# A change to a kernel

A Trainium2 kernel in raw Bass. Each change is traced through the code before it is run; then its result is given, and at the end why.

## The inputs

From the reference program:

~~~python
D_MODEL = 1024
BATCH = 1
SEQ = 256
DEPTH = 2
ATTN_WIDTH = D_MODEL // 2
HEAD_DIM = 64
N_ATTN_HEADS = ATTN_WIDTH // HEAD_DIM
DILATED_PATTERNS = ((128, 1), (512, 4), (2048, 16))
REL_BUCKETS = 32
REL_MAX_DISTANCE = 1024
SSM_WIDTH = D_MODEL - ATTN_WIDTH
SSM_GROUP = 16
SSM_GROUPS = SSM_WIDTH // SSM_GROUP
SSM_STATE = 64
STEP_MIN = 1e-3
STEP_MAX = 1e-1
PEER_HEADS = 8
PEER_KEYS = 128
PEER_EXPERTS = PEER_KEYS * PEER_KEYS
PEER_QUERY_DIM = 128
PEER_TOPK = 16
PEER_CHUNK = 128
EPS = 1e-6
NEG_INF = -1e30
kernel_name = "hybrid_dilated_attn_s5_peer_encoder"
_drawn_inputs = setup_inputs
def setup_inputs(seed: int = 0) -> dict:
    key = jax.random.key(seed)
    ks = jax.random.split(key, 24)
    f32 = jnp.float32
    def nrm(k, shape, scale):
        return jax.random.normal(k, shape, f32) * scale
    mix_in = 3 * ATTN_WIDTH + SSM_WIDTH
    ssm_shape = (DEPTH, 2, SSM_GROUPS, SSM_STATE)
    return {
        "x": nrm(ks[0], (BATCH, SEQ, D_MODEL), 1.0),
        "w_in": nrm(ks[1], (DEPTH, D_MODEL, mix_in), D_MODEL ** -0.5),
        "w_out": nrm(ks[2], (DEPTH, D_MODEL, D_MODEL), D_MODEL ** -0.5),
        "rel_bias": nrm(ks[3], (REL_BUCKETS, N_ATTN_HEADS), 0.5),
        "g_attn": 1.0 + nrm(ks[4], (DEPTH, ATTN_WIDTH), 0.05),
        "g_ssm": 1.0 + nrm(ks[5], (DEPTH, SSM_WIDTH), 0.05),
        "norm_mix": 1.0 + nrm(ks[6], (DEPTH, D_MODEL), 0.05),
        "norm_ffn": 1.0 + nrm(ks[7], (DEPTH, D_MODEL), 0.05),
        "lam_re": -0.5 + nrm(ks[8], ssm_shape, 0.01),
        "lam_im": math.pi * jnp.arange(SSM_STATE, dtype=f32) + nrm(ks[9], ssm_shape, 0.01),
        "log_step": jax.random.uniform(ks[10], (DEPTH, 2, SSM_GROUPS), f32,
                                       minval=math.log(STEP_MIN), maxval=math.log(STEP_MAX)),
        "b_re": nrm(ks[11], (DEPTH, 2, SSM_GROUPS, SSM_STATE, SSM_GROUP), (2 * SSM_GROUP) ** -0.5),
        "b_im": nrm(ks[12], (DEPTH, 2, SSM_GROUPS, SSM_STATE, SSM_GROUP), (2 * SSM_GROUP) ** -0.5),
        "c_re": nrm(ks[13], (DEPTH, 2, SSM_GROUPS, SSM_GROUP, SSM_STATE), (2 * SSM_STATE) ** -0.5),
        "c_im": nrm(ks[14], (DEPTH, 2, SSM_GROUPS, SSM_GROUP, SSM_STATE), (2 * SSM_STATE) ** -0.5),
        "d_skip": nrm(ks[15], (DEPTH, SSM_WIDTH), 1.0),
        "w_glu": nrm(ks[16], (DEPTH, SSM_WIDTH, 2 * SSM_WIDTH), SSM_WIDTH ** -0.5),
        "w_query": nrm(ks[17], (DEPTH, D_MODEL, PEER_HEADS * PEER_QUERY_DIM), D_MODEL ** -0.5),
        "sub_keys": nrm(ks[18], (DEPTH, 2, PEER_HEADS, PEER_KEYS, PEER_QUERY_DIM // 2),
                         (PEER_QUERY_DIM // 2) ** -0.5),
        "expert_u": nrm(ks[19], (DEPTH, PEER_EXPERTS, D_MODEL), D_MODEL ** -0.5),
        "expert_v": nrm(ks[20], (DEPTH, PEER_EXPERTS, D_MODEL), PEER_HEADS ** -0.5),
        "norm_final": 1.0 + nrm(ks[21], (D_MODEL,), 0.05),
    }
def setup_inputs(seed=0):
    import zlib
    import numpy as np
    out = dict(_drawn_inputs(seed))
    spreads = {}
    factors = {}
    for name, (base, spread) in spreads.items():
        noise = np.random.default_rng([zlib.crc32(name.encode()), seed]).standard_normal(out[name].shape)
        drawn = base * np.exp(spread * noise) if base else spread * noise
        out[name] = __import__('jax').numpy.asarray(drawn.astype(out[name].dtype))
    for name, factor in factors.items():
        out[name] = (out[name] * factor).astype(out[name].dtype)
    return out
~~~

## The kernel

This version passes the check below. Parts that the changes do not touch are left out, as marked.

~~~python
import concourse.bass as bass
from concourse import mybir
from contextlib import ExitStack
F32 = mybir.dt.float32
F32R = mybir.dt.float32r
U32 = mybir.dt.uint32
ALU = mybir.AluOpType
ACT = mybir.ActivationFunctionType
AX = mybir.AxisListType
P = 128
D = 1024
S = 256
DEPTH = 2
AW = 512
HD = 64
NH = 8
NQ = 4
DC = D // P
TT = S // P
NT = 8
PAIRS = NT // 2
PH = 8
PK = 128
# ... lines 24 to 33 left out
NCONST = 3 * P + 32
TOEP = 2 * S
HEAD_UPS = 6
EARLY = HEAD_UPS * PH
AHEAD = 8
HOT = 4
SLOTS = 6
BATCHES = 4
N_BATCH = S // HOT
EARLY_LD = EARLY // 4
U_LD = EARLY // 4 + (PK - EARLY) // 2
GATE_BANKS = 3
FREE_AHEAD = 3
RAW = AHEAD - FREE_AHEAD
SPLIT = PK - RAW
V_LD = EARLY_LD + (PK - EARLY) // 2
# ... lines 50 to 55 stand in the diff
            norm_final, ssm_par, ssm_b, ssm_c, consts, bucket_rows, out):
    ctx = ExitStack()
    with ctx:
        def sb(name, shape, dt=F32):
            return ctx.enter_context(nc.sbuf_tensor(name, shape, dt))
        def sem(name):
            return ctx.enter_context(nc.semaphore(name))
        cst = sb("cst", [P, NCONST])
        ident, antiident, iota = cst[:, 0:P], cst[:, P:2 * P], cst[:, 2 * P:3 * P]
        steps_ab = cst[:, 3 * P:3 * P + 32]
        iota16 = cst[:, 2 * P:2 * P + TOPK]
        gain = sb("gain", [P, 28])
        g_mix, g_ffn, g_cat, d_skip = gain[:, 0:8], gain[:, 8:16], gain[:, 16:24], gain[:, 24:28]
        tiny = sb("tiny", [P, 4])
        eps_c, half_pi_c, one_c = tiny[:, 0:1], tiny[:, 1:2], tiny[:, 2:3]
        apart = sb("apart", [P, HOT, PK])
# ... lines 72 to 76 left out
        v_hl = [sb(f"v_hl{i}", [P, 2, D], F32R) for i in range(2)]
        w_hl = [sb(f"w_hl{i}", [P, 2, S], F32R) for i in range(2)]
        u_raw = [sb(f"u_raw{i}", [P, DC, P]) for i in range(2)]
        v_raw_all = sb("v_raw", [P, 2 * D])
        v_raw = [v_raw_all[:, i * D:(i + 1) * D] for i in range(2)]
# ... lines 82 to 89 left out
        early_hl = [u_hl[0][:, :, :, :], u_hl[1][:, :, :, :]] + [
            v_hl[i][:, :, :].rearrange("p r (k n) -> p r k n", k=DC) for i in range(2)]
        iota_ps_cols = slice(S, S + PK)
        h_raw = v_hl[1][:, :, :].rearrange("p r n -> p (r n)").bitcast(F32).rearrange("p (k t) -> p k t", k=DC)
        early_raw = [u_raw[i][:, :, :].rearrange("p k n -> p (k n)") for i in range(2)] + v_raw
# ... lines 95 to 101 left out
        xs_f = take(TT * D)
        xs = xs_f.rearrange("p (a n) -> p a n", a=TT)
# ... lines 104 to 112 left out
        bias = bias_f.rearrange("p (h n) -> p h n", h=NH)
# ... lines 114 to 139 left out
        w_out_sb = arena[:, big:big + DC * D].rearrange("p (k n) -> p k n", k=DC)
        xn = arena[:, big + DC * D:big + DC * D + TT * D].rearrange("p (a n) -> p a n", a=TT)
# ... lines 142 to 150 left out
        stat = take(32)
# ... lines 152 to 158 left out
        assert big + DC * D + TT * D >= EARLY * S
# ... lines 160 to 180 left out
        xb = xs
        gfin = arena[:, TT * D:TT * D + D]
# ... lines 183 to 196 left out
        ps = ctx.enter_context(nc.psum_tensor("ps", [P, 8, 512], F32))
        toep_d = nc.dram_tensor("toep_scratch", [NH, TOEP], F32, kind="Internal")
        x_d = nc.dram_tensor("x_scratch", [P, TT * D], F32, kind="Internal")
# ... lines 200 to 210 left out
        s_layer = sem("s_layer")
        s_xsum = sem("s_xsum")
        s_rms = sem("s_rms")
# ... lines 214 to 220 left out
        s_coef = sem("s_coef")
# ... lines 222 to 272 left out
        s_hhi = sem("s_hhi")
        s_hlo = sem("s_hlo")
        s_hot1 = sem("s_hot1")
        s_hot2 = [sem(f"s_hot2_{i}") for i in range(2)]
        s_gated = sem("s_gated")
        s_hot_free = sem("s_hot_free")
        s_gmul = sem("s_gmul")
        s_gates = sem("s_gates")
        s_u_ld = [sem(f"s_u_ld{i}") for i in range(2)]
        s_v_ld = [sem(f"s_v_ld{i}") for i in range(2)]
        s_vu_ld = [sem(f"s_vu_ld{i}") for i in range(2)]
        s_uv_ld = [sem(f"s_uv_ld{i}") for i in range(2)]
        s_u_hi = sem("s_u_hi")
        s_v_hi = sem("s_v_hi")
        s_u_lo = sem("s_u_lo")
        s_v_lo = sem("s_v_lo")
# ... lines 289 to 294 stand in the diff
        s_xback = sem("s_xback")
        s_gfin = sem("s_gfin")
        s_fin = sem("s_fin")
        s_out = sem("s_out")
        block = ctx.enter_context(nc.Block())
        def col(ap, i, n=1):
            return ap[:, bass.ds(i, n)]
        def over(ap, n):
            return ap.unsqueeze(1).broadcast_to([ap.shape[0], n, ap.shape[1]])
        @block.sync
        def _(sp):
            sp.dma_start(par, ssm_par[0:1, :, :, :].rearrange("o p k n -> (o p) k n")).then_inc(s_par, 16)
            sp.dma_start(cst[:, :], consts).then_inc(s_const, 16)
            for a in range(TT):
                sp.dma_start(xs[:, a, :], x[a * P:(a + 1) * P, :]).then_inc(s_xin, 16)
            sp.wait_ge(s_relones, 1)
# ... lines 311 to 319 left out
            def load_w(it, kind, n, signal):
                sp.dma_start(w_slot[:, kind:kind + n, :, :],
                             w_in[bass.ds(it, 1), :, kind * D:(kind + n) * D].rearrange("o p n -> (o p) n")
# ... lines 323 to 332 left out
            def first_load(l, part):
# ... lines 334 to 339 left out
                else:
# ... lines 341 to 343 left out
                    sp.dma_start(bias, overlap).then_inc(s_bias, 16)
# ... lines 345 to 347 left out
            def layer(l, more):
                sp.wait_ge(s_layer, 1 + l)
                with sp.Fori(0, NQ - 1) as q:
# ... lines 351 to 367 left out
                for j in range(2):
                    sp.dma_start(w_out_sb[:, 4 * j:4 * j + 4, :],
                                 w_out[bass.ds(l, 1), :, 4 * j * D:(4 * j + 4) * D].rearrange("o p n -> (o p) n")
                                 .rearrange("p (k n) -> p k n", k=4)).then_inc(s_wout[j], 16)
                def first_u(k):
                    sp.dma_start(early_raw[k], expert_u[bass.ds(l * PK + k, 1), :, :]
# ... lines 374 to 392 left out
                def next_v(c, s):
                    sp.wait_ge(s_v_lo, l * PK + c - 1)
                    load_v(l, c, v_raw[s], s_v_ld[s])
                def early_v(c, k):
                    load_v(l, c, early_raw[k], s_vu_ld[k] if k < 2 else s_v_ld[k - 2])
                def early_u(c, k):
                    sp.dma_start(early_raw[k], expert_u[bass.ds(l * PK + c, 1), :, :]
# ... lines 400 to 408 left out
                with sp.Fori(0, PH // 2 - 1) as hp:
# ... lines 410 to 413 left out
                for c in range(EARLY, EARLY + FREE_AHEAD + 2):
                    sp.wait_ge(s_u_lo, l * SPLIT + c - (3 if c < EARLY + 2 else 1))
                    load_u(l, c, c % 2)
                    if c == EARLY + 1:
                        sp.wait_ge(s_u_mm, 2 + l * PK + EARLY)
                        sp.dma_start(h_raw, hT).then_inc(s_hraw, 16)
                for c in range(EARLY + FREE_AHEAD + 2, EARLY + AHEAD):
                    sp.wait_ge(s_u_mm, 2 + l * PK + c - 1)
                    load_u(l, c, c % 2)
                for s in range(2):
                    sp.wait_ge(s_u_mm, 2 + l * PK + EARLY + AHEAD - 1 + s)
                    early_v(s, s)
                sp.wait_ge(s_hot_free, 4 + (l + 1) * N_BATCH)
                early_v(2, 2)
                early_v(3, 3)
                with sp.Fori(0, EARLY // 4 - 1) as i:
                    for k in range(4):
                        sp.wait_ge(s_v_lo, l * PK + i * 4 + k + 1)
                        early_v(i * 4 + k + 4, k)
                for s in range(2):
                    sp.wait_ge(s_v_lo, l * PK + EARLY - 3 + s)
                    load_u(l, EARLY + AHEAD + s, s)
                for s in range(2):
                    next_v(EARLY + s, s)
                sp.wait_ge(s_wt, l * PK + PAR_READ)
                load_par(l + 1 if more else l)
                for j in range(8):
                    next_v(EARLY + j + 2, j % 2)
                    if j % 2:
                        next_u(WIDE_AT + 2 + j // 2, j // 2 % 2)
                    if j == 0:
                        sp.wait_ge(s_wt, l * PK + EARLY)
                        sp.dma_start(xs_f, x_d.ap()).then_inc(s_xback, 16)
                    elif more and j < 5:
                        if j == 1:
                            sp.wait_ge(s_wt, l * PK + W_READ)
                        first_load(l + 1, j - 1)
                def late_loads(i):
                    for s in range(2):
                        next_v(i * 2 + s + WIDE_AT + 2, s)
                        next_u(i * 2 + s + WIDE_AT + WIDE_AHEAD + 2, s)
                late_loads(0)
                sp.wait_ge(s_wt, l * PK + RAW_READ)
                load_c(l + 1 if more else l, raw_at)
                with sp.Fori(0, (WIDE - WIDE_AHEAD - 2) // 2 - 1) as i:
# ... lines 459 to 464 stand in the diff
                first_load(0, part)
# ... lines 466 to 476 stand in the diff
            pe.wait_ge(s_rel, 32)
            pe.matmul(ps[0:NH, 0, :], rel_sb, rows_sb, start=True, stop=True).then_inc(s_toep_mm, 1)
            AHEAD_BANK = (6, 6, 7, 7, 4, 4, 5, 5)
            AHEAD_HALF = (0, 1, 0, 1, 0, 1, 0, 1)
            def transposes(src, a, sem_done):
                for c in range(DC):
                    m = pe.transpose(ps[:, 2 * a + c // 4, (c % 4) * P:(c % 4 + 1) * P],
                                     src[:, a, c * P:(c + 1) * P], ident)
                    if c % 4 == 3:
                        m.then_inc(sem_done, 1)
            def keep_busy(n, bank):
                for _ in range(n):
                    pe.matmul(ps[:, bank, 0:S], ident, cst[:, 0:S], start=True, stop=True)
            with pe.Fori(0, DEPTH) as l:
                pe.wait_ge(s_toep_sb, 1)
                keep_busy(10, 7)
                for a in range(TT):
                    pe.wait_ge(s_xn, 4 * l + a + 1)
                    transposes(xn, a, s_tr)
# ... lines 496 to 610 left out
                def glu(a, ks, last=False):
# ... lines 612 to 616 left out
                    if last:
# ... lines 618 to 676 left out
                transposes(xn, 0, s_tr)
# ... lines 678 to 689 left out
                transposes(xn, 1, s_tr)
                def up(c, hl, bank, o):
# ... lines 692 to 697 left out
                    m.then_inc(s_u_mm, 1)
                def up_wide(c, hl, bank):
# ... lines 700 to 709 left out
                    high(DC - 1).then_inc(s_u_mm, 1)
# ... lines 711 to 713 left out
                def raw_chunk(n):
                    j, k = divmod(n, DC)
                    j += FREE_AHEAD
                    if k == 0:
                        pe.wait_ge(s_u_ld[j % 2], 16 * (l * U_LD + EARLY_LD + j // 2 + 1))
                        if j == FREE_AHEAD:
                            pe.wait_ge(s_hraw, 16 * (l + 1))
                        if j == 4:
                            pe.wait_ge(s_gelu, 2 + l * PK + EARLY)
                    o = AHEAD_HALF[j] * S
                    m = pe.matmul(ps[:, AHEAD_BANK[j], o:o + S], u_raw[j % 2][:, k, :], h_raw[:, k, :],
                                  start=(k == 0), stop=(k == DC - 1))
                    if k == DC - 1:
                        m.then_inc(s_u_mm, 1)
                def up_ahead(c, j, hl):
                    up(c, hl, AHEAD_BANK[j], AHEAD_HALF[j] * S)
                def down(c, s, first=False, last=False):
                    n = l * PK + c
                    pe.wait_ge(s_v_lo, n + 1)
                    pe.wait_ge(s_wt, n + 1)
                    terms = ((0, 0), (0, 1), (1, 0))
                    for a in range(TT):
                        for j, (wp, vp) in enumerate(terms):
                            for half in range(2):
# ... lines 738 to 743 stand in the diff
                    for k in range(DC):
                        m = pe.matmul(ps[:, 6, 0:S], wq_slot[s][:, k, :], hT[:, k, :],
                                      start=(k == 0), stop=(k == DC - 1))
                    m.then_inc(s_q, 1)
                def head_scores(h, s):
                    ih = l * PH + h
                    pe.wait_ge(s_qh, ih + 1)
                    pe.wait_ge(s_sc_sb, 1 + ih)
                    for half in range(2):
                        for a in range(TT):
                            m = pe.matmul(ps[:, half, a * PK:(a + 1) * PK],
                                          qh[half * 64:half * 64 + 64, a * P:(a + 1) * P],
                                          key_slot[half * 64:half * 64 + 64, s, :], start=True, stop=True)
                    m.then_inc(s_sc, 1)
                def head(h, s, following, nth):
                    for j in range(HEAD_UPS):
                        up_early(h * HEAD_UPS + j, (s * HEAD_UPS + j) % 4)
                        if following and j == 2:
                            query(h + 1, 1 - s, nth)
# ... lines 763 to 767 left out
                with pe.Fori(0, PH // 2 - 1) as hp:
# ... lines 769 to 772 left out
                up_ahead(EARLY, 0, early_hl[0])
                up_ahead(EARLY + 1, 1, early_hl[1])
# ... lines 775 to 777 left out
                        m = pe.transpose(ps[:, 2 + k // 2, (k % 2) * S + a * P:(k % 2) * S + (a + 1) * P],
                                         sel[:, k, a, :, :].rearrange("p h j -> p (h j)"), ident)
                m.then_inc(s_seltr, 1)
                up_ahead(EARLY + 2, 2, early_hl[2])
                pe.wait_ge(s_selT, l + 1)
                chunk = 0
                for t in range(N_BATCH):
                    b, batch = t % BATCHES, l * N_BATCH + t
                    pe.wait_ge(s_gates, batch + 2)
                    pe.wait_ge(s_gated, batch + 1)
                    pe.wait_ge(s_hot2[t % 2], l * (N_BATCH // 2) + t // 2 + 1)
                    for j in range(HOT):
                        m = pe.matmul(ps[:, t % GATE_BANKS, j * P:(j + 1) * P], hot2[t % BATCHES][:, j, :].bitcast(F32),
                                      hot1[b][:, j, :], start=True, stop=True)
                    m.then_inc(s_hot_free, 1)
                    if t % 5 < 4 and chunk < RAW * DC:
# ... lines 794 to 799 stand in the diff
                    for s in range(2):
                        down(i * 2 + s + 2, s)
                for j in range(AHEAD):
                    c = EARLY + j
                    down(c, j % 2)
                    if j % 2:
                        pe.wait_ge(s_gelu, 2 + l * PK + c + 1)
                        up_wide(WIDE_AT + j // 2, early_hl[j // 2 % 2], AHEAD_BANK[j])
                with pe.Fori(0, (WIDE - WIDE_AHEAD) // 4) as i:
                    for j in range(4):
                        c = i * 4 + j + WIDE_AT
                        down(c, j % 2)
                        pe.wait_ge(s_pre_late, l * WIDE + i * 4 + j + 1)
                        up_wide(c + WIDE_AHEAD, early_hl[j % 2], AHEAD_BANK[2 * j])
                for c in range(PK - WIDE_AHEAD, PK):
                    down(c, c % 2, last=(c == PK - 1))
        @block.scalar
        def _(act):
# ... lines 818 to 827 left out
            def step_powers(l):
                act.wait_ge(s_p2, l + 1)
                act.activation(sm[:, 3, :], sm[:, 2, :], ACT.Exp)
                act.activation(sm[:, 9, :], sm[:, 7, :], ACT.Sin, scale=TWO_PI_BELOW)
                act.activation(sm[:, 8, :], sm[:, 7, :], ACT.Abs)
                act.drain()
                act.activation(sm[:, 10, :], sm[:, 8, :], ACT.Sin, scale=-TWO_PI_BELOW, bias=half_pi_c)\
# ... lines 835 to 842 left out
            def squares(src, n, j, scratch):
                return act.activation(scratch[:, 0:n], src, ACT.Square, accum_out=stat[:, j:j + 1])
            with act.Fori(0, DEPTH) as l:
                table_of(ACT.Sqrt)
                for a in range(TT):
                    act.wait_ge(s_xsum, l * TT + a + 1)
                    act.wait_ge(s_xin, 16 * (a + 1))
                    squares(xs[:, a, :], D, a, turn_f)
                    act.drain()
                    act.activation(stat[:, 2 + a:3 + a], stat[:, a:a + 1], ACT.Sqrt, bias=eps_c,
                                   scale=1.0 / D).then_inc(s_rms, 1)
                table_of(ACT.Sin)
                def angles(g):
# ... lines 856 to 859 left out
                    act.activation(tab[:, 0, tiles, :], tab[:, 0, tiles, :], ACT.Sin, scale=TWO_PI_BELOW)
                    act.activation(tab[:, 1, tiles, :], tab[:, 1, tiles, :], ACT.Sin, scale=-TWO_PI_BELOW,
                                   bias=half_pi_c).then_inc(s_tab, 1)
# ... lines 863 to 869 left out
                def copy_qk(q):
                    act.wait_ge(s_proj, 3 + 3 * (l * NQ + q) + 2)
                    act.activation(qT, ps[:, 1, 0:S], ACT.Copy, scale=HD ** -0.5)
# ... lines 873 to 878 left out
                def exps(q, head):
                    act.wait_ge(s_max, (l * NQ + q) * 2 + head + 1)
                    for a in range(TT):
                        s = 2 * head + a
                        m = act.activation(probs[:, s, :], ps[:, SCORE_BANK[head], a * S:(a + 1) * S], ACT.Exp,
                                           bias=stat[:, 8 + s:9 + s], accum_out=stat[:, 12 + s:13 + s])
# ... lines 885 to 901 left out
                for q in range(NQ):
                    more = q + 1 < NQ
                    angles(q * PAIRS + 3)
                    if more:
# ... lines 906 to 910 left out
                    if more:
                        angles(q * PAIRS + 4)
                    copy_probs(q, 0)
                    if more:
# ... lines 915 to 917 left out
                    if more:
# ... lines 919 to 925 left out
                act.activation(stat[:, 20:22], stat[:, 16:18], ACT.Sqrt, bias=eps_c, scale=1.0 / AW)\
                    .then_inc(s_rms, 1)
# ... lines 928 to 932 left out
                table_of(ACT.Sqrt)
# ... lines 934 to 937 left out
                act.activation(stat[:, 22:24], stat[:, 18:20], ACT.Sqrt, bias=eps_c, scale=1.0 / AW)\
                    .then_inc(s_rms, 1)
                def high_u(c, s, nth):
                    act.wait_ge(s_u_ld[s], 16 * (l * U_LD + nth + 1))
                    act.wait_ge(s_u_mm, 2 + l * PK + c - 1)
                    act.activation(u_hl[s][:, 0, :, :], u_raw[s][:, :, :], ACT.Copy).then_inc(s_u_hi, 1)
                def high_early(c, k, nth, free=True):
                    if k < 2:
                        act.wait_ge(s_u_ld[k], 16 * (l * U_LD + nth + 1))
                    else:
                        act.wait_ge(s_uv_ld[k - 2], 16 * (l * EARLY_LD + nth + 1))
                    if free:
                        act.wait_ge(s_u_mm, 2 + l * PK + c - 3)
                    act.activation(early_hl[k][:, 0, :, :], early_raw[k].rearrange("p (k n) -> p k n", k=DC),
                                   ACT.Copy).then_inc(s_u_hi, 1)
                def high_ahead(j):
                    act.wait_ge(s_u_ld[j % 2], 16 * (l * U_LD + EARLY_LD + j // 2 + 1))
                    act.wait_ge(s_u_mm, 2 + l * PK + EARLY + j - 3)
                    act.activation(early_hl[j % 4][:, 0, :, :], u_raw[j % 2][:, :, :], ACT.Copy).then_inc(s_u_hi, 1)
                act.wait_ge(s_u_mm, 2 + l * PK)
                high_early(0, 0, 0, False)
                high_early(1, 1, 0, False)
                table_of(ACT.Sqrt)
                for a in range(TT):
                    act.wait_ge(s_x1, TT * l + a + 1)
                    squares(xs[:, a, :], D, a, probs_f)
                    act.drain()
                    act.activation(stat[:, 2 + a:3 + a], stat[:, a:a + 1], ACT.Sqrt, bias=eps_c,
                                   scale=1.0 / D).then_inc(s_rms, 1)
# ... lines 967 to 969 left out
                def high_v(c, s, raw, signal, nth):
                    act.wait_ge(signal, 16 * nth)
                    act.wait_ge(s_v_mm, 2 + l * PK + c - 1)
                    act.activation(v_hl[s][:, 0, :], raw, ACT.Copy).then_inc(s_v_hi, 1)
                def gelu_early(c, s):
                    act.drain()
                    act.wait_ge(s_u_mm, 2 + l * PK + c + 1)
# ... lines 977 to 979 left out
                def gelu(c, j):
                    n = l * PK + c
                    if j % 2 == 0:
                        act.wait_ge(s_u_mm, 2 + n + 2)
# ... lines 984 to 995 left out
                def head(h, s, following, nth, last=False):
                    for j in range(HEAD_UPS):
                        c, k = h * HEAD_UPS + j, s * HEAD_UPS + j
                        if not last or j < HEAD_UPS - 3:
                            high_early(c + 3, (k + 3) % 4, nth + (k + 3) // 4)
# ... lines 1001 to 1011 left out
                with act.Fori(0, PH // 2 - 1) as hp:
                    head(hp * 2, 0, True, hp * 3)
                    head(hp * 2 + 1, 1, True, hp * 3)
                head(PH - 2, 0, True, 3 * PH // 2 - 3)
                head(PH - 1, 1, False, 3 * PH // 2 - 3, last=True)
                act.wait_ge(s_topd, l + 1)
                act.activation(sel[:, 2, :, :, :], sel[:, 2, :, :, :], ACT.Exp).then_inc(s_gexp, 1)
                act.wait_ge(s_seltr, l + 1)
                act.activation(ps[:, 3, iota_ps_cols], iota, ACT.Copy)
                act.activation(sel_T[:, 0:2, :], ps[:, 2, :].rearrange("p (k t) -> p k t", k=2), ACT.Copy)
                act.activation(sel_T[:, 2, :], ps[:, 3, 0:S], ACT.Copy).then_inc(s_selT, 1)
                def hot_squares(t):
                    if t > 1:
                        act.wait_ge(s_hot2[1], l * (N_BATCH // 2) + t // 2)
                    for j in range(HOT):
                        o = t * HOT + j
                        act.activation(apart[:, j, :], iota, ACT.Square, scale=-1.0, bias=sel_T[:, 1, o:o + 1])
                def hot_second(t):
                    act.drain()
# ... lines 1031 to 1036 stand in the diff
                hot_squares(3)
                for t in range(N_BATCH):
                    if t % 2 == 0 and t + 3 < N_BATCH:
                        hot_second(t + 3)
                    if t % 2 and t + 4 < N_BATCH:
                        hot_squares(t + 4)
                    if t == 0:
                        act.wait_ge(s_hraw, 16 * (l + 1))
                    act.wait_ge(s_gmul, l * N_BATCH + t + 1)
# ... lines 1046 to 1059 stand in the diff
                def late_v(c, s, nth):
                    high_v(c, s, v_raw[s], s_v_ld[s], l * V_LD + EARLY_LD + nth + 1)
                for j in range(AHEAD):
                    if j % 2 == 0:
                        gelu(EARLY + j, j)
                        gelu(EARLY + j + 1, j + 1)
                    late_v(EARLY + j, j % 2, j // 2)
                    if j % 2:
                        high_u(WIDE_AT + j // 2, j // 2 % 2, EARLY_LD + AHEAD // 2 + j // 4)
                    if j == 0:
                        act.wait_ge(s_wt, l * PK + PAR_READ)
                        step_sizes(l + 1)
                    if j == 3:
                        step_powers(l + 1)
                    if j >= AHEAD - 2:
                        gelu_wide(j - AHEAD + 2, j % 2)
                with act.Fori(0, (WIDE - WIDE_AHEAD) // 4) as i:
                    for j in range(4):
                        late_v(i * 4 + j + WIDE_AT, j % 2, i * 2 + j // 2 + AHEAD // 2)
                        high_u(i * 4 + j + WIDE_AT + WIDE_AHEAD, j % 2,
                               i * 2 + j // 2 + EARLY_LD + (AHEAD + WIDE_AHEAD) // 2)
                        gelu_wide(i * 4 + j + 2, j % 2)
                for j in range(WIDE_AHEAD):
                    n = WIDE - WIDE_AHEAD + j
                    late_v(WIDE_AT + n, j % 2, AHEAD // 2 + n // 2)
# ... lines 1085 to 1097 stand in the diff
            dve.memset(fence[:, :], 0.0)
            dve.memset(eps_c, EPS)
            dve.memset(one_c, 1.0)
            dve.memset(half_pi_c, HALF_PI).then_inc(s_memset, 1)
            dve.sem_inc(s_hot_free, 4)
            dve.sem_inc(s_gates, 4)
            for counter in (s_u_mm, s_v_mm, s_gelu, s_pp, s_drive):
                dve.sem_inc(counter, 2)
            for counter in (s_outc, s_outs):
                dve.sem_inc(counter, SLOTS)
            dve.sem_inc(s_proj, 3)
            dve.sem_inc(s_xsum, TT)
            dve.sem_inc(s_y, 4)
            dve.sem_inc(s_bu, NT)
            for counter in (s_layer, s_qk_sb, s_v_sb, s_attn, s_pT, s_pv, s_ysum, s_yT,
                            s_ptr, s_sc, s_sc_sb, s_sc_used):
                dve.sem_inc(counter, 1)
            def tt(o, a, b, op):
                return dve.tensor_tensor(o, a, b, op)
# ... lines 1117 to 1122 left out
            def step_angles(l):
# ... lines 1124 to 1129 left out
                dve.tensor_scalar(whole, turns, ROUND, ROUND, ALU.add, ALU.subtract)
# ... lines 1131 to 1140 left out
            def fine_angles(part):
                if part == 0:
                    dve.drain()
                    dve.tensor_scalar(sm[:, 11, :], sm[:, 6, :], GRID14, GRID14, ALU.add, ALU.subtract)
                    dve.drain()
                    tt(sm[:, 12, :], sm[:, 6, :], sm[:, 11, :], ALU.subtract)
                    dve.drain()
                    tt(angle, wide(11), ab, ALU.mult)
                if part == 1:
                    dve.drain()
                    dve.tensor_scalar(angle_t, angle, ROUND, ROUND, ALU.add, ALU.subtract)
                    dve.drain()
                    tt(angle, angle, angle_t, ALU.subtract)
# ... lines 1154 to 1162 left out
            def coefficients(l, part):
# ... lines 1164 to 1173 left out
                if part == 1:
                    dve.drain()
                    dve.reciprocal(den, den)
# ... lines 1177 to 1183 left out
                if part == 2:
                    dve.drain()
                    tt(f_im, f_im, tmp, ALU.subtract)
# ... lines 1187 to 1191 left out
                    dve.tensor_scalar(nf_im, f_im, -1.0, None, ALU.mult).then_inc(s_coef, 1)
# ... lines 1193 to 1198 left out
            with dve.Fori(0, DEPTH) as l:
                def normed(a, count):
                    dve.wait_ge(s_rms, count)
                    dve.reciprocal(stat[:, 4 + a:5 + a], stat[:, 2 + a:3 + a])
                    dve.drain()
                    dve.tensor_scalar(xn[:, a, :], xs[:, a, :], stat[:, 4 + a:5 + a], None, ALU.mult)\
# ... lines 1205 to 1216 left out
                def block_turns(g):
# ... lines 1218 to 1237 left out
                    dve.tensor_scalar(tab[:, 1, tiles, :], turns_ps, ROUND, ROUND, ALU.add, ALU.subtract)
                    dve.drain()
                    tt(tab[:, 0, tiles, :], turns_ps, tab[:, 1, tiles, :], ALU.subtract).then_inc(s_turns, 1)
# ... lines 1241 to 1260 left out
                def row_max(q, head):
                    dve.wait_ge(s_score, (l * NQ + q) * 2 + head + 1)
                    dve.tensor_reduce(stat[:, 8 + 2 * head:10 + 2 * head],
                                      ps[:, SCORE_BANK[head], :].rearrange("p (a n) -> p a n", a=TT), AX.X, ALU.max,
                                      negate=True).then_inc(s_max, 1)
                def attn_out(q):
                    dve.wait_ge(s_pv, 1 + l * NQ + q + 1)
                    dve.reciprocal(stat[:, 24:28], stat[:, 12:16])
                    dve.drain()
                    for s in range(4):
                        m = dve.tensor_scalar(attn[:, s % 2, (q * 2 + s // 2) * HD:(q * 2 + s // 2 + 1) * HD],
                                              ps[:, 2, s * HD:(s + 1) * HD], stat[:, 24 + s:25 + s], None,
# ... lines 1273 to 1312 left out
                dve.wait_ge(s_rms, 6 * l + 3)
                dve.reciprocal(stat[:, 20:22], stat[:, 20:22])
                dve.drain()
                for a in range(TT):
                    dve.tensor_scalar(mixn[:, a, 0:AW], attn[:, a, :], stat[:, 20 + a:21 + a], None, ALU.mult)\
# ... lines 1318 to 1326 left out
                def add_x(a, half):
                    dve.wait_ge(s_wo, 4 * l + 2 * a + half + 1)
                    o = xs[:, a, half * 512:(half + 1) * 512]
# ... lines 1330 to 1332 left out
                def low_h(a):
                    dve.wait_ge(s_hhi, TT * l + a + 1)
                    cols = slice(a * P, (a + 1) * P)
                    tt(h_hl[:, 1, :, cols], hT[:, :, cols], h_hl[:, 0, :, cols].bitcast(F32), ALU.subtract)\
# ... lines 1337 to 1341 left out
                dve.wait_ge(s_rms, 6 * l + 4)
                dve.reciprocal(stat[:, 22:24], stat[:, 22:24])
                dve.drain()
                for a in range(TT):
                    dve.tensor_scalar(mixn[:, a, AW:D], ssm[:, a, :], stat[:, 22 + a:23 + a], None, ALU.mult)\
# ... lines 1347 to 1373 left out
                with dve.Fori(0, PH) as h:
# ... lines 1375 to 1392 left out
                    tt(sel[:, 2, :, bass.ds(h, 1), :].rearrange("p a o j -> p a (o j)"), top,
                       top[:, :, 0:1].broadcast_to([P, TT, TOPK]), ALU.subtract)
# ... lines 1395 to 1411 left out
                dve.reciprocal(gsum, gsum)
                dve.drain()
                tt(sel[:, 2, :, :, :], sel[:, 2, :, :, :], gsum.unsqueeze(3).broadcast_to([P, TT, PH, TOPK]),
                   ALU.mult).then_inc(s_sel, 1)
                def hot_firsts(t):
                    dve.wait_ge(s_hot_free, l * N_BATCH + t + 2)
                    tt(hot1_pair[t % BATCHES // 2], ps[:, 3, iota_ps_cols].unsqueeze(1).broadcast_to([P, 2 * HOT, PK]),
                       sel_T[:, 0, t * HOT:(t + 2) * HOT].unsqueeze(2).broadcast_to([P, 2 * HOT, PK]),
                       ALU.is_equal).then_inc(s_hot1, 2)
                def hot_second(t):
                    if t % 2 == 0:
                        dve.wait_ge(s_hot_free, l * N_BATCH + t + 1)
                        tt(hot2[t % BATCHES], ps[:, 3, iota_ps_cols].unsqueeze(1).broadcast_to([P, HOT, PK]),
                           sel_T[:, 1, t * HOT:(t + 1) * HOT].unsqueeze(2).broadcast_to([P, HOT, PK]),
                           ALU.is_equal).then_inc(s_hot2[0], 1)
                def gate_early(t):
                    dve.wait_ge(s_hot_free, BATCHES + l * N_BATCH + t + 1)
# ... lines 1429 to 1434 stand in the diff
                hot_second(1)
                dve.wait_ge(s_gelu, 2 + l * PK + EARLY)
                for t in range(N_BATCH):
                    if t + 2 < N_BATCH:
                        if t % 2 == 0:
# ... lines 1440 to 1449 stand in the diff
                        .then_inc(s_u_lo, 1)
                def weights_early(c, s):
                    dve.wait_ge(s_v_mm, 2 + l * PK + c - 1)
                    g = gates[:, bass.ds(c, 1), :].rearrange("p o t -> p (o t)")
                    dve.tensor_scalar(w_hl[s][:, 0, :], g, 1.0, None, ALU.mult)
                    dve.drain()
                    tt(w_hl[s][:, 1, :], g, w_hl[s][:, 0, :].bitcast(F32), ALU.subtract).then_inc(s_wt, 1)
                def weights(c, s):
                    n = l * PK + c
                    dve.wait_ge(s_gelu, 2 + n + 1)
                    dve.wait_ge(s_v_mm, 2 + n - 1)
                    g = gates[:, bass.ds(c, 1), :].rearrange("p o t -> p (o t)")
                    tt(w_hl[s][:, 0, :], act_w[:, s, :], g, ALU.mult)
                    tt(act_w[:, s, :], act_w[:, s, :], g, ALU.mult)
                    dve.drain()
# ... lines 1465 to 1474 stand in the diff
                    dve.wait_ge(s_wt, l * PK + WIDE_AT + n - 1)
                    dve.wait_ge(s_u_mm, 2 + l * PK + WIDE_AT + n + 1)
                    dve.tensor_reduce(act_w[:, s, :], ps[:, bank, :].rearrange("p (r t) -> p t r", r=2), AX.X, ALU.add)                        .then_inc(s_pre_late, 1)
                for j in range(AHEAD):
                    weights(EARLY + j, j % 2)
                    low_v(EARLY + j, j % 2, v_raw[j % 2])
                    if j % 2:
                        low_u(WIDE_AT + j // 2, j // 2 % 2)
                    if j >= AHEAD - 2:
                        pre_wide(j - AHEAD + 2, j % 2, WIDE_BANK[j - AHEAD + 2])
                    if j == 1:
                        step_angles(l + 1)
                    if j in (2, 3, 4, 5):
                        fine_angles(j - 2)
                    if j in (5, 6, 7):
                        coefficients(l + 1, j - 5)
                with dve.Fori(0, (WIDE - WIDE_AHEAD) // 4) as i:
                    for j in range(4):
                        c = i * 4 + j + WIDE_AT
                        weights(c, j % 2)
                        low_v(c, j % 2, v_raw[j % 2])
                        low_u(c + WIDE_AHEAD, j % 2)
                        pre_wide(i * 4 + j + 2, j % 2, WIDE_BANK[(j + 2) % 4])
                for j in range(WIDE_AHEAD):
                    n = WIDE - WIDE_AHEAD + j
                    weights(WIDE_AT + n, j % 2)
# ... lines 1501 to 1510 stand in the diff
                        if half and a + 1 < TT:
                            m.then_inc(s_xsum, 1)
# ... lines 1513 to 1526 stand in the diff
                return pool.tensor_tensor(o, a, b, op)
            def low_early(l, c, k):
                pool.wait_ge(s_u_hi, l * SPLIT + c + 1)
                tt(early_hl[k][:, 1, :, :], early_raw[k].rearrange("p (k n) -> p k n", k=DC),
                   early_hl[k][:, 0, :, :].bitcast(F32), ALU.subtract).then_inc(s_u_lo, 1)
            def low_ahead(l, j):
                pool.wait_ge(s_u_hi, l * SPLIT + EARLY + j + 1)
                tt(early_hl[j % 4][:, 1, :, :], u_raw[j % 2][:, :, :],
                   early_hl[j % 4][:, 0, :, :].bitcast(F32), ALU.subtract).then_inc(s_u_lo, 1)
            def c_terms(l, raw, tmp):
                pool.wait_ge(s_coef, l + 1)
                pool.wait_ge(s_c_ld, 16 * (l + 1))
                tt(fence[:, 3:4], fence[:, 4:5], fence[:, 4:5], ALU.add)
                for half in range(2):
                    tiles = slice(half * 2 * NT, (half + 1) * 2 * NT)
                    def f(i):
                        return sm[:, i, tiles].unsqueeze(2).broadcast_to([P, 2 * NT, 32])
                    cre, cim, c = raw[:, tiles, 0, :], raw[:, tiles, 1, :], c_half[half]
# ... lines 1545 to 1548 left out
                    tt(c[:, 0, :, :], tmp[:, 0, :, :], tmp[:, 1, :, :], ALU.subtract)
                    tt(c[:, 1, :, :], tmp[:, 1, :, :], tmp[:, 0, :, :], ALU.subtract)
# ... lines 1551 to 1558 left out
            with pool.Fori(0, DEPTH) as l:
                def drives(q, n):
# ... lines 1561 to 1563 left out
                    tt(z[:, 1, :], z[:, 1, :], turn2[:, s, 0, :], ALU.subtract).then_inc(s_drive, 1)
# ... lines 1565 to 1580 left out
                with pool.Fori(0, EARLY_LD) as i:
# ... lines 1582 to 1586 left out
                for t in range(N_BATCH):
                    pool.wait_ge(s_hot1, l * N_BATCH + t + 1)
# ... lines 1589 to 1593 left out
def kernel(x, w_in, w_out, rel_bias, g_attn, g_ssm, norm_mix, norm_ffn, lam_re, lam_im, log_step,
           b_re, b_im, c_re, c_im, d_skip, w_glu, w_query, sub_keys, expert_u, expert_v, norm_final):
# ... lines 1596 to 1599 left out
    L = DEPTH
# ... lines 1601 to 1605 left out
    a_w_out = lay(w_out, (L, DC, P, D), (0, 2, 1, 3), (L, P, DC * D))
    a_w_glu = lay(w_glu, (L, 4, P, D), (0, 2, 1, 3), (L, P, 4 * D))
# ... lines 1608 to 1610 left out
    a_v = lay(expert_v, (L, PK, PK, D), (0, 1, 2, 3), (L * PK, PK, D))
# ... lines 1612 to 1644 left out
    ins = {
        "x_in": np.ascontiguousarray(np.asarray(x).reshape(S, D)), "w_in": a_w_in, "w_out": a_w_out,
        "w_glu": a_w_glu, "w_query": a_w_query, "keys": a_keys, "expert_u": a_u, "expert_v": a_v,
        "rel_bias": np.ascontiguousarray(rel_bias), "gains": a_gain,
        "norm_final": np.ascontiguousarray(norm_final), "ssm_par": a_par, "ssm_b": a_b, "ssm_c": a_c,
# ... lines 1650 to 1654 left out
    args.append(nc.dram_tensor("out_x", (S, D), F32, kind="ExternalOutput").ap())
    encoder(nc, *args)
    r = run_bass_kernel_spmd(nc, [{f"in_{k}": a for k, a in ins.items()}], core_ids=[0])
    return r.results[0]["out_x"].reshape(1, S, D)
~~~

## The check

Each version is built for the chip and then run in the instruction-level simulator with its race detector on. The run must end, and the outputs must be finite and agree with the reference within bounds. A version can fail by a data race, a semaphore race, a deadlock, NaN or inf, wrong values, a read of memory that it has not written, or a refusal by the build. The simulator fills memory that was never written with NaN and refuses most reads of bytes that still belong to an earlier tile.

## Change 1, to the kernel above

~~~diff
--- before.py
+++ after.py
@@ -50,6 +50,7 @@
 WIDE_AT = EARLY + AHEAD
 WIDE = PK - WIDE_AT
 WIDE_AHEAD = 4
+FIRST_V = (N_BATCH - 7, N_BATCH - 4)
 assert HOT * BATCHES * PK == 2 * D
 assert EARLY % 8 == 0 and AHEAD == 2 * WIDE_AHEAD and (WIDE - WIDE_AHEAD) % 4 == 0
 def encoder(nc, x, w_in, w_out, w_glu, w_query, keys, expert_u, expert_v, rel_bias, gains,
@@ -289,6 +290,7 @@
         s_u_mm = sem("s_u_mm")
         s_hraw = sem("s_hraw")
         s_v_mm = sem("s_v_mm")
+        s_first_half = sem("s_first_half")
         s_gelu = sem("s_gelu")
         s_pre_late = sem("s_pre_late")
         s_wt = sem("s_wt")
@@ -459,6 +461,9 @@
                     late_loads(i + 1)
                 for c in range(PK - WIDE_AHEAD, PK):
                     next_v(c, c % 2)
+                if not more:
+                    sp.wait_ge(s_coef, l + 2)
+                    sp.dma_start(gfin, norm_final.partition_broadcast(P)).then_inc(s_gfin, 16)
             first_load(0, 0)
             load_c(0, first_c)
             for part in range(1, 4):
@@ -466,11 +471,10 @@
             with sp.Fori(0, DEPTH - 1) as l:
                 layer(l, True)
             layer(DEPTH - 1, False)
-            sp.wait_ge(s_layer, 1 + DEPTH)
-            sp.dma_start(gfin, norm_final.partition_broadcast(P)).then_inc(s_gfin, 16)
-            sp.wait_ge(s_fin, 1)
-            sp.dma_start(out.rearrange("(a p) n -> p a n", p=P), xn).then_inc(s_out, 16)
-            sp.wait_ge(s_out, 16)
+            for a in range(TT):
+                sp.wait_ge(s_fin, a + 1)
+                sp.dma_start(out[a * P:(a + 1) * P, :], xn[:, a, :]).then_inc(s_out, 16)
+            sp.wait_ge(s_out, 16 * TT)
         @block.tensor
         def _(pe):
             pe.wait_ge(s_const, 16)
@@ -738,6 +742,8 @@
                                 m = pe.matmul(ps[:, 2 * a + half, :], w_hl[s][:, wp, a * P:(a + 1) * P],
                                               v_hl[s][:, vp, half * 512:(half + 1) * 512],
                                               start=(first and j == 0), stop=(last and j == 2))
+                        if last and a == 0:
+                            m.then_inc(s_first_half, 1)
                     m.then_inc(s_v_mm, 1)
                 def query(h, s, nth):
                     pe.wait_ge(s_wq[s], 32 * (l * (PH // 2) + nth + 1))
@@ -794,6 +800,7 @@
                         raw_chunk(chunk)
                         chunk += 1
                 assert chunk == RAW * DC
+                pe.wait_ge(s_gates, 4 + (l + 1) * N_BATCH)
                 down(0, 0, first=True)
                 down(1, 1)
                 with pe.Fori(0, EARLY // 2 - 1) as i:
@@ -1031,6 +1038,11 @@
                     act.wait_ge(s_hot_free, l * N_BATCH + t + 1)
                     act.activation(hot2[t % BATCHES], apart[:, :, :], ACT.Relu, scale=-1.0, bias=one_c)\
                         .then_inc(s_hot2[1], 1)
+                def high_early_v(c, k, nth):
+                    if k < 2:
+                        high_v(c, k % 2, early_raw[k], s_vu_ld[k], l * EARLY_LD + nth + 1)
+                    else:
+                        high_v(c, k % 2, early_raw[k], s_v_ld[k - 2], l * V_LD + nth + 1)
                 act.drain()
                 hot_squares(1)
                 hot_second(1)
@@ -1046,14 +1058,15 @@
                     act.activation(gates[:, EARLY:PK, t * HOT:(t + 1) * HOT],
                                    ps[:, t % GATE_BANKS, :].rearrange("p (t c) -> p c t", c=PK)[:, EARLY:PK, :],
                                    ACT.Copy).then_inc(s_gates, 1)
+                    if t in FIRST_V:
+                        act.wait_ge(s_u_mm, 2 + l * PK + EARLY + AHEAD)
+                        high_early_v(FIRST_V.index(t), FIRST_V.index(t), 0)
                 act.wait_ge(s_hot_free, 4 + (l + 1) * N_BATCH)
-                act.wait_ge(s_u_mm, 2 + l * PK + EARLY + AHEAD)
-                with act.Fori(0, EARLY // 4) as i:
+                high_early_v(2, 2, 0)
+                high_early_v(3, 3, 0)
+                with act.Fori(0, EARLY // 4 - 1) as i:
                     for k in range(4):
-                        if k < 2:
-                            high_v(i * 4 + k, k % 2, early_raw[k], s_vu_ld[k], l * EARLY_LD + i + 1)
-                        else:
-                            high_v(i * 4 + k, k % 2, early_raw[k], s_v_ld[k - 2], l * V_LD + i + 1)
+                        high_early_v(i * 4 + k + 4, k, i + 1)
                 def gelu_wide(n, s):
                     act.wait_ge(s_pre_late, l * WIDE + n + 1)
                     act.activation(act_w[:, s, :], act_w[:, s, :], ACT.Gelu).then_inc(s_gelu, 1)
@@ -1085,13 +1098,14 @@
                     if j < 2:
                         gelu_wide(n + 2, j % 2)
             table_of(ACT.Sqrt)
-            act.wait_ge(s_layer, 1 + DEPTH)
             for a in range(TT):
+                act.wait_ge(s_xsum, DEPTH * TT + a + 1)
                 if a:
                     act.drain()
                 squares(xs[:, a, :], D, a, turn_f)
-            act.drain()
-            act.activation(stat[:, 2:4], stat[:, 0:2], ACT.Sqrt, bias=eps_c, scale=1.0 / D).then_inc(s_rms, 1)
+                act.drain()
+                act.activation(stat[:, 2 + a:3 + a], stat[:, a:a + 1], ACT.Sqrt, bias=eps_c,
+                               scale=1.0 / D).then_inc(s_rms, 1)
         @block.vector
         def _(dve):
             dve.memset(rel_sb, 1.0).then_inc(s_relones, 1)
@@ -1429,6 +1443,10 @@
                     place = gates[:, 0:EARLY, t * HOT:(t + 1) * HOT]
                     tt(place, place, ps[:, t % GATE_BANKS, :].rearrange("p (t c) -> p c t", c=PK)[:, 0:EARLY, :],
                        ALU.mult).then_inc(s_gmul, 1)
+                def low_v(c, s, raw):
+                    dve.wait_ge(s_v_hi, l * PK + c + 1)
+                    tt(v_hl[s][:, 1, :], raw, v_hl[s][:, 0, :].bitcast(F32), ALU.subtract)\
+                        .then_inc(s_v_lo, 1)
                 dve.wait_ge(s_selT, l + 1)
                 hot_firsts(0)
                 hot_second(0)
@@ -1440,10 +1458,9 @@
                             hot_firsts(t + 2)
                         hot_second(t + 2)
                     gate_early(t)
-                def low_v(c, s, raw):
-                    dve.wait_ge(s_v_hi, l * PK + c + 1)
-                    tt(v_hl[s][:, 1, :], raw, v_hl[s][:, 0, :].bitcast(F32), ALU.subtract)\
-                        .then_inc(s_v_lo, 1)
+                    if t - 2 in FIRST_V:
+                        c = FIRST_V.index(t - 2)
+                        low_v(c, c, early_raw[c])
                 def low_u(c, s):
                     dve.wait_ge(s_u_hi, l * SPLIT + c - RAW + 1)
                     tt(u_hl[s][:, 1, :, :], u_raw[s][:, :, :], u_hl[s][:, 0, :, :].bitcast(F32), ALU.subtract)\
@@ -1465,10 +1482,15 @@
                     tt(w_hl[s][:, 1, :], act_w[:, s, :], w_hl[s][:, 0, :].bitcast(F32), ALU.subtract)\
                         .then_inc(s_wt, 1)
                 dve.drain()
-                with dve.Fori(0, EARLY // 4) as i:
+                weights_early(0, 0)
+                weights_early(1, 1)
+                for k in range(2, 4):
+                    weights_early(k, k % 2)
+                    low_v(k, k % 2, early_raw[k])
+                with dve.Fori(0, EARLY // 4 - 1) as i:
                     for k in range(4):
-                        weights_early(i * 4 + k, k % 2)
-                        low_v(i * 4 + k, k % 2, early_raw[k])
+                        weights_early(i * 4 + k + 4, k % 2)
+                        low_v(i * 4 + k + 4, k % 2, early_raw[k])
                 dve.wait_ge(s_gates, 4 + (l + 1) * N_BATCH)
                 dve.memset(fence[:, 2:3], 0.0)
                 def pre_wide(n, s, bank):
@@ -1501,10 +1523,13 @@
                     low_v(WIDE_AT + n, j % 2, v_raw[j % 2])
                     if j < 2:
                         pre_wide(n + 2, j % 2, WIDE_BANK[(n + 2) % 4])
-                dve.wait_ge(s_v_mm, 2 + (l + 1) * PK)
                 dve.wait_ge(s_xback, 16 * (l + 1))
                 dve.wait_ge(s_c, 2 * (l + 2))
                 for a in range(TT):
+                    if a == 0:
+                        dve.wait_ge(s_first_half, l + 1)
+                    else:
+                        dve.wait_ge(s_v_mm, 2 + (l + 1) * PK)
                     for half in range(2):
                         o = xs[:, a, half * 512:(half + 1) * 512]
                         m = tt(o, o, ps[:, 2 * a + half, :], ALU.add)
@@ -1513,14 +1538,13 @@
                 m.then_inc(s_xsum, 1)
                 dve.wait_ge(s_xsum, (l + 2) * TT)
                 dve.memset(fence[:, 2:3], 0.0).then_inc(s_layer, 1)
-            dve.wait_ge(s_rms, 6 * DEPTH + 1)
-            dve.reciprocal(stat[:, 4:6], stat[:, 2:4])
             dve.wait_ge(s_gfin, 16)
-            dve.drain()
             for a in range(TT):
-                m = dve.scalar_tensor_tensor(xn[:, a, :], xs[:, a, :], stat[:, 4 + a:5 + a], gfin,
-                                             ALU.mult, ALU.mult)
-            m.then_inc(s_fin, 1)
+                dve.wait_ge(s_rms, 6 * DEPTH + a + 1)
+                dve.reciprocal(stat[:, 4 + a:5 + a], stat[:, 2 + a:3 + a])
+                dve.drain()
+                dve.scalar_tensor_tensor(xn[:, a, :], xs[:, a, :], stat[:, 4 + a:5 + a], gfin,
+                                         ALU.mult, ALU.mult).then_inc(s_fin, 1)
         @block.gpsimd
         def _(pool):
             def tt(o, a, b, op):
~~~

### Trace

1. The hunks in order.
 - `FIRST_V = (57, 60)`, since `N_BATCH` = 64.
 - New semaphore `s_first_half`.
 - SP: the `gfin` load moves into the last `layer`, behind `s_coef`. The output becomes two DMAs behind `s_fin` 1 and 2.
 - PE: `s_first_half` is raised after a = 0 of the last `down`. A wait on `s_gates` precedes `down(0)`.
 - ACT: `high_early_v`. Chunks 0 and 1 are split after gate batches 57 and 60, chunks 2 and 3 after the loop, and the Fori starts at chunk 4. The final norm goes per row tile on `s_xsum`.
 - DVE: `low_v` is defined earlier. `low_v(0)` runs at t = 59 and `low_v(1)` at t = 62. The early weights are peeled. The residual add for a = 0 waits on `s_first_half`. The final norm goes per tile.

2. Chunk indices and load counts. The old code waited on `l*EARLY_LD + i + 1` for chunk i*4+k with k < 2, and on `l*V_LD + i + 1` for k = 2 and 3. The new first trip uses nth = 0 for chunks 0 to 3, then nth = i+1 for chunk i*4+k+4. With 11 trips (48//4 - 1) the last chunk is 10*4+3+4 = 47, nth = 11, awaiting 16*12 in layer 0. SP issues one `early_v` load per slot before its own 11 trips, so 12 in all. The `s_v_hi` order is 0, 1, 2, 3, 4..., as `low_v` expects with c+1. Counts agree.

3. Is `v_hl[0]` or `v_hl[1]` still in use at t = 57 or 60? `v_hl[1]` holds `h_raw`, and `v_hl[0]` is `early_hl[2]`, read by `up_ahead(EARLY + 2, ...)`. ACT waits for `s_u_mm` >= 2 + l*128 + 56. Increments in the layer by then: 48 early, 3 ahead, 5 raw, total 56. The Trainium skill's TensorE page says matmuls complete in program order, so 56 covers both readers. `high_v` also waits for `s_v_mm` >= 2 + l*128 + c - 1, which covers the previous layer.

4. Could `hot2` live in `v_hl[0]`? Its `.bitcast(F32)` hints at F32R storage, and its declaration is in lines left out. The printed order tests this. DVE and ACT write `hot2` after `s_selT`, which follows `s_seltr`. `up_ahead(EARLY + 2, 2, early_hl[2])` is issued after `s_seltr`, and no wait on `s_u_mm` stands between `s_selT` and the first `hot2` writes. Were they the same bytes, the passing version would already hold a race. `w_hl` fits instead: in each layer PE reads it in `down`, issued only after the gate batches. In a layer, SP loads `expert_v` chunks into `v_raw` only after `s_hot_free` reaches 4 + (l+1)*64, and `early_v(2, 2)` keeps that wait. `v_hl[0]` is therefore free of hot data by this argument.

5. Source bytes of the early splits. `early_raw[0]` and `[1]` are `u_raw`. SP loads them after `s_u_mm` in-layer counts 55 and 56. The last raw chunks, j = 6 and j = 7, use slots 0 and 1 and produce exactly those counts. ACT waits for `s_vu_ld[k]`. DVE reads the raw tile after `s_v_hi`, which follows ACT's wait. SP refills slot 0 only after `s_v_lo` 1. Closed.

6. Deadlock at t = 57? PE issues a raw chunk when t%5 < 4. Forty chunks end at t = 48, so ACT's wait needs only batches up to 48. DVE's `low_v(0)` follows `gate_early(59)` and needs `s_v_hi` 1. ACT gives it after its gates 57, which need `s_gmul` 58, already given by `gate_early(57)`. `low_v(1)` at t = 62 needs ACT past t = 60, which needs `s_gmul` 61.
 ACT before that, at t = 60, runs `hot_second(63)`, which needs `s_hot_free` 64, that is 60 batches. PE batch 59 needs `s_gates` 61, or 57 ACT batches (0 to 56), done. Its gated `hot1` 59 comes from `hot_firsts(58)`, issued by DVE at t = 56. Batches 60 to 63 need `hot_firsts(60)` and `(62)`, issued at DVE t = 58 and 60; the latter lies behind `low_v(0)`, which ACT releases at t = 57. No cycle.

7. Peeled downs. `weights_early(0)` and `(1)` need `s_v_mm` 1 and 2, already there. PE `down(0)` needs `s_v_lo` 1 and `s_wt` 1. `weights_early(2)` needs `s_v_mm` 3, i.e. `down(0)`. ACT `high_v(2)` needs 3 as well, so `v_hl[0]` is free. For chunk 3 both need 4, i.e. `down(1)`, which needs only `s_v_lo` 2 and `s_wt` 2. In the middle, chunk 4 needs 5, i.e. `down(2)`, which needs `low_v(2)` and `weights_early(2)`, both earlier. Closed.

8. PSUM at `down(0)`. `down` writes banks 0 to 3, while gates sit in banks 0 to 2 and the iota copy in bank 3. Formerly the first high split followed every ACT gate read; now `s_v_lo` 1 does not imply that. The new `pe.wait_ge(s_gates, 4 + (l + 1) * N_BATCH)` replaces it: 4 initial plus 64 per layer is reached only after ACT's last read. DVE's reads of banks 0 to 3 end before its `dve.drain()` and the first `s_wt`. Closed by those two waits.

9. `s_first_half`. In the last `down`, m after a = 0 is the last matmul on bank 1, and in-order completion covers bank 0. m is rebound before `s_v_mm`, so neither instruction carries both. It occurs once per layer, so DVE waits for l+1. DVE then reads banks 0 and 1 while PE writes banks 2 and 3. The Trainium skill's PSUM page allows different banks at once. Tile a = 1 still waits for `s_v_mm`.

10. Earlier `s_xsum`. ACT's next-layer `squares` may now run while PE finishes the second half. It writes `turn_f` and `stat`. PE then reads `w_hl` and `v_hl`, which are separate `sb` tensors. DVE waits for `s_c` before either add, so the `c_terms` results are done. Values: initial TT = 2, plus 2 per layer. The final waits are 5 and 6, which match tile 0 and tile 1 of layer 1.

11. Final norm. `s_rms` gains six per layer, so 13 and 14 are the two final increments. ACT drains between `accum_out` and Sqrt, and DVE drains between reciprocal and use. `s_fin` gets two increments. SP stores rows a*128 to a*128+127 from `xn[:, a, :]`, the old layout. Two DMAs share `s_out`, but only the full 32 is awaited, so no partial value is used.

12. Early `gfin`: the bytes `arena[:, 2048:3072]`. Who owns them late in layer 1? The takes after `xs_f` are left out. `xs_f` itself is refilled once `s_wt` shows 48 chunks consumed, so neighbouring low gate chunks are plausibly consumed too. SP reaches the new load after `next_v(127)`, which required `s_v_lo` 126 in the layer. `first_load(l + 1, ...)` is skipped when `more` is false, so no weight or bias load collides. `s_coef` = l+2 = 3 is reached (one initial, one per layer) and places DVE's `step_angles`, `fine_angles` and `coefficients` writes before the DMA. Pool's `c_terms` may still run. Its raw input is loaded only after `RAW_READ`, in a region freed later than the `xs` one; its `tmp` and `c_half` places are left out. No printed line puts them in `gfin`.
 `turn_f` and `gfin` were already used concurrently at the end of the old version, so those two are disjoint.

13. Weighing. Ring counts, PSUM reuse, first-half signalling and the final norm all close. The riskiest new access in the printed lines is the early write of `v_hl`, closed by ACT's `act.wait_ge(s_u_mm, 2 + l * PK + EARLY + AHEAD)`; the PSUM side is closed by the new `s_gates` wait. The remaining doubt is the `gfin` load against Pool's unseen scratch. The forecast is a pass.

Verdict before the run: it passes the check (chance of passing: 82 in 100).

### Result

The version passed the check. It also gave the right result on a Trainium2 chip.

## Why change 1 passed

A near version failed with a data race:

~~~text
PsumBankConflict: PSUM bank conflict (core 0): PE WRITE(ps) and the earlier Activation READ(ps) both use PSUM bank 0, partitions 0-31, and nothing orders them: the earlier instruction is Activation instruction #527 and engine PE is only synchronized with Activation instructions through #526.
Prior Instruction I-5588 : ACT Activation wait:S[s_gmul]>=R[Activation_tmp_5561] out=[dt.float32@arena_set+12540:[[32768, 128], [256, 80], [1, 4]]] in=[dt.float32@ps_set+48:[[4096, 128], [1, 80], [128, 4]], 0, 1, 0] func=ActivationFunctionType.Copy  update:S[s_gates]++1
[cut]
~~~

From that version to this one:

~~~diff
--- before.py
+++ after.py
@@ -51,5 +51,5 @@
 WIDE = PK - WIDE_AT
 WIDE_AHEAD = 4
-FIRST_V = (N_BATCH - 4, N_BATCH - 2)
+FIRST_V = (N_BATCH - 7, N_BATCH - 4)
 assert HOT * BATCHES * PK == 2 * D
 assert EARLY % 8 == 0 and AHEAD == 2 * WIDE_AHEAD and (WIDE - WIDE_AHEAD) % 4 == 0
@@ -801,4 +801,5 @@
                         chunk += 1
                 assert chunk == RAW * DC
+                pe.wait_ge(s_gates, 4 + (l + 1) * N_BATCH)
                 down(0, 0, first=True)
                 down(1, 1)
@@ -1458,6 +1459,6 @@
                         hot_second(t + 2)
                     gate_early(t)
-                    if t - 1 in FIRST_V:
-                        c = FIRST_V.index(t - 1)
+                    if t - 2 in FIRST_V:
+                        c = FIRST_V.index(t - 2)
                         low_v(c, c, early_raw[c])
                 def low_u(c, s):
~~~

The easiest place to break was PSUM reuse at `down(0)`. It writes banks 0 to 3, while ACT still copies gate batches out of `t % GATE_BANKS`, banks 0 to 2. Before the change, chunk 0's high split came after ACT's whole gate loop, so the path ACT, `s_v_hi`, `low_v`, `s_v_lo`, PE ordered every gate read. Now the splits of chunks 0 and 1 sit after batches 57 and 60, so that path no longer covers the copies of batches 61 to 63. `pe.wait_ge(s_gates, 4 + (l + 1) * N_BATCH)` does: 4 initial plus 64 per layer, reached only when the last copy completes.

The near version lacks this line and has `FIRST_V` = (60, 62). Its message names a PE write against an ACT read of bank 0. The read's output offset 12540 is 48*256 + 252, that is chunk 48, batch 63, and 63 % 3 = 0. "Only synchronized through #526" fits the split of chunk 1 after batch 62 (likely #526), directly before that copy #527. Moving `FIRST_V` earlier alone would leave three copies uncovered (not run).

The rule that two engines may not touch one bank and quadrant unordered comes from the message, and the Trainium skill's PSUM page agrees.

The trace in hindsight. The forecast was right. Step 8 decided it: it saw that `s_v_lo` 1 no longer implies the last ACT gate read and named the new wait. Step 4 placed `hot2` by inference, partly from what the passing version would otherwise hold, since its declaration is left out. Step 12 rested on left-out lines for what neighbours `gfin`; its "plausibly consumed too" is now supported: offset 12540 = 48*256 + 252 puts `gates` at arena offset 0, so `gfin` at 2048 to 3071 covers chunks 8 to 11, consumed long before. The pass settles, for this simulator run, the doubt about Pool's scratch against the early `gfin` load. Step 13 ranked the `v_hl` write above the PSUM reuse, where the near version actually failed.

To carry over. When work that also served as the last link ordering an engine's PSUM reads is moved earlier into the read loop, list the reads that now come after it and check that the next writer of those banks waits on the final read's own count or on a later signal that still implies that read.
